# A change to a kernel

A Trainium2 kernel in Tile. Each change is traced through the code before it is run; then its result is given, and at the end why.

## The reference

~~~python
import math
import jax, jax.numpy as jnp
from jax import lax
import numpy as np
D_MODEL = 1024
BATCH = 1
SEQ = 2048
DEPTH = 1
D_MIX = D_MODEL
D_POOL = D_MIX // 2
D_SSM = D_MIX - D_POOL
POOL_WINDOWS = (2, 4, 8, 16)
N_POOL_GROUPS = len(POOL_WINDOWS)
POOL_GROUP = D_POOL // N_POOL_GROUPS
SSM_GROUP = 16
N_SSM_GROUPS = D_SSM // SSM_GROUP
SSM_STATE = 64
D_FF = -(-8 * D_MODEL // (3 * 256)) * 256
RMS_EPS = 1e-6
DT_MIN = 1e-3
DT_MAX = 1e-1
kernel_name = "hybrid_pool_s5_parallel_heads"
def rmsnorm(x, g):
    xf = x.astype(jnp.float32)
    y = xf * lax.rsqrt(jnp.mean(xf * xf, axis=-1, keepdims=True) + RMS_EPS)
    return y.astype(x.dtype) * g
def pool_mixer(u, w_pool, scale):
    b, l, _ = u.shape
    ug = u.astype(jnp.float32).reshape(b, l, N_POOL_GROUPS, POOL_GROUP)
    cs = jnp.cumsum(ug, axis=1)
    n_pos = jnp.arange(1, l + 1, dtype=jnp.float32)
    diffs = []
    for gi, w in enumerate(POOL_WINDOWS):
        c = cs[:, :, gi]
        lagged = jnp.pad(c, ((0, 0), (w, 0), (0, 0)))[:, :l]
        mean = (c - lagged) / jnp.minimum(n_pos, float(w))[None, :, None]
        diffs.append(mean - ug[:, :, gi])
    d = jnp.stack(diffs, axis=2)
    y = jnp.einsum('blgc,gcd->blgd', d, w_pool.astype(jnp.float32)).reshape(b, l, D_POOL)
    return (y * scale.astype(jnp.float32)).astype(u.dtype)
def _complex_affine_combine(e1, e2):
    a1r, a1i, b1r, b1i = e1
    a2r, a2i, b2r, b2i = e2
    ar = a2r * a1r - a2i * a1i
    ai = a2r * a1i + a2i * a1r
    br = a2r * b1r - a2i * b1i + b2r
    bi = a2r * b1i + a2i * b1r + b2i
    return ar, ai, br, bi
def ssm_mixer(u, lam_re, lam_im, log_dt, b_re, b_im, c_re, c_im, d_skip, w_glu, b_glu):
    f32 = jnp.float32
    bsz, l, _ = u.shape
    ug = u.astype(f32).reshape(bsz, l, N_SSM_GROUPS, SSM_GROUP)
    lr, li = lam_re.astype(f32), lam_im.astype(f32)
    dt = jnp.exp(log_dt.astype(f32))[:, None]
    mag = jnp.exp(lr * dt)
    abar_r = mag * jnp.cos(li * dt)
    abar_i = mag * jnp.sin(li * dt)
    den = lr * lr + li * li
    nr, ni = abar_r - 1.0, abar_i
    coef_r = (nr * lr + ni * li) / den
    coef_i = (ni * lr - nr * li) / den
    br, bi = b_re.astype(f32), b_im.astype(f32)
    bbar_r = coef_r[..., None] * br - coef_i[..., None] * bi
    bbar_i = coef_r[..., None] * bi + coef_i[..., None] * br
    bu_r = jnp.einsum('blgh,gph->blgp', ug, bbar_r)
    bu_i = jnp.einsum('blgh,gph->blgp', ug, bbar_i)
    a_r = jnp.broadcast_to(abar_r, (1, l, N_SSM_GROUPS, SSM_STATE))
    a_i = jnp.broadcast_to(abar_i, (1, l, N_SSM_GROUPS, SSM_STATE))
    _, _, s_r, s_i = lax.associative_scan(_complex_affine_combine, (a_r, a_i, bu_r, bu_i), axis=1)
    y = (jnp.einsum('blgp,ghp->blgh', s_r, c_re.astype(f32))
         - jnp.einsum('blgp,ghp->blgh', s_i, c_im.astype(f32))
         + d_skip.astype(f32) * ug).reshape(bsz, l, D_SSM)
    y = jax.nn.gelu(y)
    y = y * jax.nn.sigmoid(y @ w_glu.astype(f32) + b_glu.astype(f32))
    return y.astype(u.dtype)
def swiglu(h, w_gate, w_up, w_down):
    return (jax.nn.silu(h @ w_gate) * (h @ w_up)) @ w_down
def setup_inputs(seed: int = 0) -> dict:
    key = jax.random.key(seed)
    ks = jax.random.split(key, 24)
    f32 = jnp.float32
    nrm = lambda k, s, sc: jax.random.normal(k, s, f32) * sc
    res_scale = (2 * DEPTH) ** -0.5
    n_idx = jnp.arange(SSM_STATE, dtype=f32)
    lam_re = -0.5 + nrm(ks[5], (DEPTH, N_SSM_GROUPS, SSM_STATE), 0.01)
    lam_im = math.pi * n_idx[None, None, :] + nrm(ks[6], (DEPTH, N_SSM_GROUPS, SSM_STATE), 0.01)
    log_dt = jax.random.uniform(ks[7], (DEPTH, N_SSM_GROUPS), f32, math.log(DT_MIN), math.log(DT_MAX))
    return {
        "x": nrm(ks[0], (BATCH, SEQ, D_MODEL), 1.0),
        "norm_mix": 1.0 + nrm(ks[1], (DEPTH, D_MODEL), 0.02),
        "w_in": nrm(ks[2], (DEPTH, D_MODEL, D_MIX), D_MODEL ** -0.5),
        "w_pool": nrm(ks[3], (DEPTH, N_POOL_GROUPS, POOL_GROUP, POOL_GROUP), POOL_GROUP ** -0.5),
        "pool_scale": 1.0 + nrm(ks[4], (DEPTH, D_POOL), 0.02),
        "lam_re": lam_re,
        "lam_im": lam_im,
        "log_dt": log_dt,
        "b_re": nrm(ks[8], (DEPTH, N_SSM_GROUPS, SSM_STATE, SSM_GROUP), (2 * SSM_GROUP) ** -0.5),
        "b_im": nrm(ks[9], (DEPTH, N_SSM_GROUPS, SSM_STATE, SSM_GROUP), (2 * SSM_GROUP) ** -0.5),
        "c_re": nrm(ks[10], (DEPTH, N_SSM_GROUPS, SSM_GROUP, SSM_STATE), (2 * SSM_STATE) ** -0.5),
        "c_im": nrm(ks[11], (DEPTH, N_SSM_GROUPS, SSM_GROUP, SSM_STATE), (2 * SSM_STATE) ** -0.5),
        "d_skip": nrm(ks[12], (DEPTH, N_SSM_GROUPS, SSM_GROUP), 1.0),
        "w_glu": nrm(ks[13], (DEPTH, D_SSM, D_SSM), D_SSM ** -0.5),
        "b_glu": nrm(ks[14], (DEPTH, D_SSM), 0.01),
        "w_out": nrm(ks[15], (DEPTH, D_MIX, D_MODEL), D_MIX ** -0.5 * res_scale),
        "norm_ffn": 1.0 + nrm(ks[16], (DEPTH, D_MODEL), 0.02),
        "w_gate": nrm(ks[17], (DEPTH, D_MODEL, D_FF), D_MODEL ** -0.5),
        "w_up": nrm(ks[18], (DEPTH, D_MODEL, D_FF), D_MODEL ** -0.5),
        "w_down": nrm(ks[19], (DEPTH, D_FF, D_MODEL), D_FF ** -0.5 * res_scale),
        "norm_final": 1.0 + nrm(ks[20], (D_MODEL,), 0.02),
    }
def reference(x, norm_mix, w_in, w_pool, pool_scale, lam_re, lam_im, log_dt, b_re, b_im,
              c_re, c_im, d_skip, w_glu, b_glu, w_out, norm_ffn, w_gate, w_up, w_down,
              norm_final):
    h = x
    for i in range(DEPTH):
        u = rmsnorm(h, norm_mix[i]) @ w_in[i]
        u_pool, u_ssm = u[..., :D_POOL], u[..., D_POOL:]
        y_pool = pool_mixer(u_pool, w_pool[i], pool_scale[i])
        y_ssm = ssm_mixer(u_ssm, lam_re[i], lam_im[i], log_dt[i], b_re[i], b_im[i],
                          c_re[i], c_im[i], d_skip[i], w_glu[i], b_glu[i])
        h = h + jnp.concatenate([y_pool, y_ssm], axis=-1) @ w_out[i]
        h = h + swiglu(rmsnorm(h, norm_ffn[i]), w_gate[i], w_up[i], w_down[i])
    return rmsnorm(h, norm_final)
_drawn_inputs = setup_inputs
def setup_inputs(seed=0):
    import zlib
    import numpy as np
    out = dict(_drawn_inputs(seed))
    spreads = {}
    factors = {'norm_mix': 5.755,
     'pool_scale': 6.846,
     'lam_re': 64.0,
     'lam_im': 43.616,
     'log_dt': 44.56,
     'b_re': 61.28,
     'b_im': 62.256,
     'c_re': 62.248,
     'c_im': 61.488,
     'b_glu': 200.0,
     'norm_ffn': 16.771,
     'norm_final': 25.868}
    for name, (base, spread) in spreads.items():
        noise = np.random.default_rng([zlib.crc32(name.encode()), seed]).standard_normal(out[name].shape)
        drawn = base * np.exp(spread * noise) if base else spread * noise
        out[name] = __import__('jax').numpy.asarray(drawn.astype(out[name].dtype))
    for name, factor in factors.items():
        out[name] = (out[name] * factor).astype(out[name].dtype)
    return out
~~~

## The kernel

This version passes the check below. Parts that the changes do not touch are left out, as marked.

~~~python
import math
from collections import deque
from contextlib import ExitStack
import numpy as np
import concourse.bass as bass
import concourse.tile as tile
from concourse import mybir
from concourse._compat import with_exitstack
from concourse.masks import make_identity
F32 = mybir.dt.float32
F32R = mybir.dt.float32r
I32 = mybir.dt.int32
ALU = mybir.AluOpType
ACTF = mybir.ActivationFunctionType
MUL, ADD, SUB = ALU.mult, ALU.add, ALU.subtract
D = 1024
KD = D // 128
# ... lines 18 to 24 stand in the diff
        self.pool, self.free_ids, self.of = pool, deque(f"{tag}{i}" for i in range(n)), {}
        self.count = 0
    def __call__(self, shape, dt=F32):
# ... lines 28 to 34 left out
    def free(self, *ts):
        for t in ts:
            tag, _ = self.of.pop(id(t))
            self.free_ids.append(tag)
# ... lines 39 to 44 stand in the diff
    def _go(self, e, ap, a, b):
# ... lines 46 to 57 stand in the diff
        self.eng(e).tensor_tensor(out, a, b, op=op)
        self._cost(e, out)
    def ts(self, e, out, a, s0, s1, op0, op1=None):
        if op1 is None:
            self.eng(e).tensor_scalar(out, a, s0, None, op0=op0)
        else:
            self.eng(e).tensor_scalar(out, a, s0, s1, op0=op0, op1=op1)
        self._cost(e, out)
    def stt(self, e, out, a, s, b, op0, op1):
        self.eng(e).scalar_tensor_tensor(out=out, in0=a, scalar=s, in1=b, op0=op0, op1=op1)
        self._cost(e, out)
    def cp(self, e, out, a):
        self.eng(e).tensor_copy(out, a)
        self._cost(e, out)
    def act(self, out, a, func=ACTF.Copy, **kw):
        self.nc.scalar.activation(out=out, in_=a, func=func, **kw)
        self._go("a", out, 0.22, 0.83e-3)
# ... lines 75 to 84 stand in the diff
            s[0] = self.now if r is None else r
        except StopIteration:
            self.sides.remove(s)
    def poll(self):
# ... lines 89 to 94 stand in the diff
        n = 0
        while s in self.sides:
            self.poll()
            self.now += 0.25
            n += 1
            assert n < 4000, "a stream that cannot end"
    def until(self, cond):
        n = 0
        while not cond():
            self.poll()
            self.now += 0.25
            n += 1
            assert n < 4000, "a wait that cannot end"
    def run(self, gen):
# ... lines 109 to 111 left out
def hybrid_kernel(ctx: ExitStack, tc: tile.TileContext, x4, win, wpl, wglu, wout, wg, wu, wd, vecs, pinv,
                  prm, bep, bst, cst, dsk, out4):
    nc = tc.nc
    cpool = ctx.enter_context(tc.tile_pool(name="const", bufs=1))
    spool = ctx.enter_context(tc.tile_pool(name="slots", bufs=1))
    ppool = ctx.enter_context(tc.tile_pool(name="psum", bufs=1, space=bass.MemoryType.PSUM))
    dpool = ctx.enter_context(tc.tile_pool(name="dram", bufs=1, space=bass.MemoryType.DRAM))
    B, S, T = Slots(spool, "b", NB_), Slots(spool, "s", NS_), Slots(spool, "t", NT_)
    PS = Slots(ppool, "p", 8)
    fl = Flow(nc)
    tt, ts, stt, cp, act, mm = fl.tt, fl.ts, fl.stt, fl.cp, fl.act, fl.mm
    def bank():
        return PS([128, 512])
# ... lines 125 to 131 stand in the diff
    nwt = cpool.tile([128, 4, 4], F32, name="nwt")
    sgn = cpool.tile([128, 2], F32, name="sgn")
    psw = cpool.tile([128, 4], F32, name="psw")
    gmix, gffn, gfin = vec[:, 0:8], vec[:, 8:16], vec[:, 16:24]
    pscale, bglu = vec[:, 24:28], vec[:, 28:32]
# ... lines 137 to 140 left out
    def load(dst, src):
        nc.sync.dma_start(dst, src)
    def split(raw, hi, lo, g=None, e="v"):
        if g is None:
            act(hi, raw)
            tt(e, lo, raw, hi.bitcast(F32), SUB)
        else:
            act(hi, raw, scale=g)
            stt(e, lo, raw, g, hi.bitcast(F32), MUL, SUB)
    def sq_add(acc, src, first, e="g"):
        sq = S([128, 2, 512])
        act(sq, src, ACTF.Square)
        if first:
            return sq
        tt(e, acc, acc, sq, ADD)
        S.free(sq)
        return acc
    def rsqrt_cols(acc, idx, e="g"):
        s1 = T([128, 512])
        tt(e, s1, acc[:, 0, :], acc[:, 1, :], ADD)
        S.free(acc)
        yield max(fl.t["a"], fl.t[e]) + 0.5
        ps = bank()
        for j in range(4):
            mm(ps[:, j:j + 1], s1[:, j * 128:(j + 1) * 128], mean, True, True, 0.07)
        T.free(s1)
        a, y, h, hh = (nwt[:, i, :] for i in range(4))
        ts("v", a, ps[:, 0:4], EPS, None, ADD)
        PS.free(ps)
        ts("v", h.bitcast(I32), a.bitcast(I32), 1, None, ALU.logical_shift_right)
        ts("v", y.bitcast(I32), h.bitcast(I32), -1.0, float(0x5F3759DF), MUL, ADD)
        for i in range(3):
            tt("v", h, y, y, MUL)
            tt("v", h, h, a, MUL)
            ts("v", h, h, -0.5, 1.5, MUL, ADD)
            tt("v", rstd[:, idx, :] if i == 2 else y, y, h, MUL)
        yield fl.t["v"] + 1.5
    def rbank(idx):
        diag = T([128, 4, 128])
        for j in range(4):
            ts("v", diag[:, j, :], ident, rstd[:, idx, j:j + 1], None, MUL)
        yield fl.t["v"] + 0.3
        ps = bank()
        for j in range(4):
            mm(ps[:, j * 128:(j + 1) * 128], ones, diag[:, j, :], True, True, 0.22)
# ... lines 186 to 218 stand in the diff
        PS.free(ps)
        Rt[tb] = r
    def a_unit(key, tb, m, ps, last, after_q=None):
        hi, lo = whl[m]
        for q in range(4):
            xh, xl = xhl[key, tb, q]
            for i in range(2):
                k = 2 * q + i
                mm(ps, hi[:, k, :], xh[:, i, :], k == 0, False)
                mm(ps, hi[:, k, :], xl[:, i, :], False, False)
                mm(ps, lo[:, k, :], xh[:, i, :], False, k == 7)
            if last:
                S.free(*xhl.pop((key, tb, q)))
# ... lines 232 to 258 stand in the diff
        cur, prev = u, None
        for l in range(gi + 1):
            s = 1 << l
            yield from room(1, 3)
            nxt = S([128, 8, 128])
            hl = halo[:, gi, l, :]
            if s < 8:
                tt("g", nxt[:, s:8, :], cur[:, s:8, :], cur[:, 0:8 - s, :], ADD)
                tt("g", nxt[:, 0:s, 1:128], cur[:, 0:s, 1:128], cur[:, 8 - s:8, 0:127], ADD)
                tt("g", nxt[:, 0:s, 0], cur[:, 0:s, 0], hl[:, 8 - s:8], ADD)
            else:
                tt("g", nxt[:, :, 1:128], cur[:, :, 1:128], cur[:, :, 0:127], ADD)
                tt("g", nxt[:, :, 0], cur[:, :, 0], hl, ADD)
            if half == 0:
                cp("g", hl, cur[:, :, 127])
            if prev is not None:
                S.free(prev)
            cur = prev = nxt
            yield fl.t["g"] - 2.0
        if half == 0:
            tt("g", cur[:, :, 0:2], cur[:, :, 0:2], pin[:, gi], MUL)
        act(u, u, scale=float(w))
        tt("g", cur, cur, u, SUB)
# ... lines 282 to 306 stand in the diff
    def reduce_angle(a, n1):
        c1 = 6.28125
# ... lines 309 to 336 stand in the diff
        load(W[:, 0:3, :], prm)
        load(raw[:, 0:2], bep)
        bs = S([128, 2, 32, 16])
        load(bs, bst)
        cs_ = S([128, 2, 32, 16])
# ... lines 342 to 412 stand in the diff
        b_r, b_i = raw[:, 0], raw[:, 1]
        tt("g", raw[:, 2], cib, b_i, MUL)
        tt("g", bb[:, 0], crb, b_r, MUL)
        tt("g", bb[:, 0], bb[:, 0], raw[:, 2], SUB)
        tt("g", raw[:, 2], cib, b_r, MUL)
        tt("g", bb[:, 1], crb, b_i, MUL)
        tt("g", bb[:, 1], bb[:, 1], raw[:, 2], ADD)
# ... lines 420 to 435 stand in the diff
    def room(n, keep):
        while S.left() < n + keep:
            yield fl.now + 0.5
    def banks(n):
        while PS.left() < n + 2:
            yield fl.now + 0.5
    mats, tabs, made = {}, {}, set()
    def ssm_table(s, e, keep):
        yield from room(2, keep)
# ... lines 445 to 447 left out
        asn, acs = ss["asn"], ss["acs"]
        fs, fc = wide(asn[:, 0, q, :], 2, sh), wide(acs[:, 0, q, :], 2, sh)
# ... lines 450 to 462 left out
    def ssm_build(b, e, keep):
        yield from room(3, keep)
        pw, bb, bs, cs_ = ss["pw"], ss["bb"], ss["bs"], ss["cs"]
        Q = slice(4 * b, 4 * b + 4)
# ... lines 467 to 471 left out
        br, bi = wide(bb[:, 0, Q, :], 2, sh), wide(bb[:, 1, Q, :], 2, sh)
# ... lines 473 to 507 left out
        for h in range(2):
            ps = bank()
            for i in range(4):
                gg = 8 * b + 4 * h + i
                mm(ps[0:16, i * 128:i * 128 + 16], bs[:, 0, gg, :], cs_[:, 0, gg, :], True, True, 0.07)
                mm(ps[0:16, i * 128 + 16:(i + 1) * 128], bs[:, 0, gg, :],
# ... lines 514 to 516 left out
            tt("v", X[:, 4 * h:4 * h + 4, 0:16], pv[:, :, 0:16], ss["dd"][:, 8 * b + 4 * h:8 * b + 4 * h + 4, :], ADD)
# ... lines 518 to 520 left out
        for j in range(8):
            r = 7 - j
            load(T0[r * 16:(r + 1) * 16, :, 16 * j:128], X[:, :, 0:128 - 16 * j])
# ... lines 524 to 540 stand in the diff
            yield fl.now + 0.5
        GT, U = mats[b][0], Ut[b]
        yield from banks(2)
        pr, pi = bank(), bank()
        for q in range(2):
            for ri, ps in ((0, pr), (1, pi)):
                for e in range(2):
                    mm(ps[64 * e:64 * e + 64, q * 256:(q + 1) * 256],
                       GT[:, 2 * half + q, ri, 64 * e:64 * e + 64], U[:, 4 * half + 2 * q + e, :], True, True, 0.22)
        vin[s] = (pr, pi)
        if half:
            S.free(GT)
    def ssm_out(s, st):
        b, half = divmod(s, 2)
        CA, T0 = mats[b][1:]
        U = Ut[b]
        for h in range(2):
            yield from banks(1)
            ps = bank()
            for i in range(2):
                g = 2 * h + i
                o = ps[:, i * 256:(i + 1) * 256]
                mm(o, T0[:, 4 * half + g, :], U[:, 4 * half + g, :], True, False, 0.44)
                mm(o, CA[:, 4 * half + g].rearrange("p l h -> p (l h)"), st[:, g, :], False, True, 0.44)
            act(U[:, 4 * half + 2 * h:4 * half + 2 * h + 2, :], ps.rearrange("p (g c) -> p g c", g=2),
                ACTF.Gelu_apprx_tanh)
            PS.free(ps)
            yield
        S.free(st)
        made.add(s)
        if half:
            mats.pop(b)
            S.free(CA, T0)
    vin = {}
    def ssm_lane(keep):
        for s in range(8):
            if s == 0:
                yield from ssm_in(0)
            while s not in tabs or s not in vin:
                yield fl.now + 0.5
            yield from room(3, keep)
            w, tmp, st = S([128, 2, 512]), S([128, 2, 512]), S([128, 4, 256])
            tab, rho = tabs[s], ss["rho"]
            pr, pi = vin.pop(s)
            c, sn = (tab[:, i].rearrange("p q c -> p (q c)") for i in range(2))
            tt("v", w[:, 0], pr, c, MUL)
            tt("v", tmp[:, 0], pi, sn, MUL)
            tt("v", w[:, 1], pi, c, MUL)
            tt("v", tmp[:, 1], pr, sn, MUL)
            PS.free(pr, pi)
            tt("v", w[:, 0], w[:, 0], tmp[:, 0], ADD)
# ... lines 592 to 607 stand in the diff
                tt("v", tmp[:, 1], w[:, 1 - i], sn, MUL)
# ... lines 609 to 617 stand in the diff
        v = ys[b].rearrange("(g h) j a c -> j h g (a c)", h=16)
        for j in range(8):
            load(v[j], U[j * 16:(j + 1) * 16])
        B.free(U)
    def ssm_tables(keep):
        for s in range(8):
            while len(tabs) > 2:
# ... lines 625 to 633 stand in the diff
            yield from ssm_build(b, e, keep)
        T.free(ss["bb"])
        S.free(ss["pw"], ss["bs"], ss["cs"])
    def ssm_io():
        for b in range(4):
            yield from ssm_load_u(b)
            if b:
                while not {2 * b - 2, 2 * b - 1} <= made:
                    yield fl.now + 0.5
                ssm_store(b - 1)
        while not {6, 7} <= made:
            yield fl.now + 0.5
# ... lines 646 to 655 stand in the diff
        while late and (late[0][0] in Rt or len(late) > n):
            tb = late[0][0]
            if tb not in Rt:
                fl.drain(st_side[tb])
            a1_out(*late.popleft())
    def a1_out(tb, mi, ps):
# ... lines 662 to 675 stand in the diff
           Rt[tb].rearrange("p (j c) -> p j c", j=4), MUL)
        PS.free(ps)
# ... lines 678 to 684 stand in the diff
            hooks.setdefault((tb, mi), []).append(lambda: f(*a))
# ... lines 686 to 692 stand in the diff
        for gi in range(4):
# ... lines 694 to 732 stand in the diff
        wr = {}
        def wo_load(m):
            wr[m] = S([128, 8, 128])
# ... lines 736 to 742 stand in the diff
                wo[m] = (S([128, 8, 128], F32R), S([128, 8, 128], F32R))
            split(raw, *wo[m][:2])
            S.free(raw)
        def gl_load(i):
            wr["g", i] = S([128, 2, 4, 128])
            for k in range(2):
                load(wr["g", i][:, k], wglu[2 * i + k])
        def gl_split(i):
            raw = wr.pop(("g", i))
            gl[i] = (S([128, 2, 4, 128], F32R), S([128, 2, 4, 128], F32R))
            split(raw, *gl[i])
            S.free(raw)
        yr, yh = {}, {}
        def y_load(tb, i):
            t = yr[tb, i] = S([128, 2, 512])
            for k in range(2):
                kk = 2 * i + k
# ... lines 760 to 773 left out
        def glu(tb):
            zh = {}
            for m in range(4):
                ps = bank()
                wh, wl = gl[m // 2]
# ... lines 779 to 798 left out
        def y_ssm(tb, keep=2):
# ... lines 800 to 808 left out
        def y_pool(tb, keep=2):
# ... lines 810 to 817 left out
        def h_in(tb, keep=2):
# ... lines 819 to 822 left out
        def w_part(tb, m, ks, ps):
            hi, lo = wo[m][:2]
# ... lines 825 to 839 left out
        def h2_make(idx, tb):
            ps = yield from rbank(idx)
            for q in range(4):
                hi, lo = S([128, 2, 512], F32R), S([128, 2, 512], F32R)
# ... lines 844 to 857 left out
        def h_store(tb):
            for q in range(4):
                load(hs[tb][q], ht[tb, q])
                S.free(ht.pop((tb, q)))
        def b_weights():
# ... lines 863 to 865 left out
            for n, t in enumerate(todo + [None]):
                if t is not None:
                    (ld, _), i = pick(t)
                    yield from room(1, 4)
                    ld(i)
# ... lines 871 to 877 stand in the diff
                    sp(i)
        for p in pool_sides[:4]:
            fl.drain(p)
        wprep = fl.side(b_weights())
        yp = fl.side(y_pool(0, 3))
        fl.drain(yp)
        early = []
        for m in range(5):
            fl.until(lambda: m in wo)
            early.append(bank())
            yield from w_part(0, m, range(4), early[m])
        for p in prep + ssm:
# ... lines 890 to 896 stand in the diff
        fl.drain(hin)
        fin = {}
        fr, fw = {}, {}
        def f_load(f, which):
            t = fr[f, which] = S([128, 1024])
            load(t, {"g": wg, "u": wu, "d": wd}[which][f])
        def f_split(f, which):
            raw = fr.pop((f, which))
            if which == "d":
                t = B([128, 2, 8, 128], F32R)
# ... lines 907 to 909 left out
            split(raw.rearrange("p (k c) -> p k c", k=8), *fw[f, which][:2])
# ... lines 911 to 917 left out
        for tb in range(4):
            nxt = []
            for m in range(8):
                if tb < 3:
# ... lines 922 to 925 left out
                    elif m == 5:
                        nxt.append(fl.side(h_in(tb + 1)))
# ... lines 928 to 933 left out
                fl.until(lambda: m in wo)
# ... lines 935 to 937 left out
                    ps, ks = bank(), range(8)
                yield from w_part(tb, m, ks, ps)
# ... lines 940 to 946 stand in the diff
            for n in nxt:
                fl.drain(n)
# ... lines 949 to 953 left out
        def gu_unit(f, tb, last):
            pg, pu = bank(), bank()
            for ps, which in ((pg, "g"), (pu, "u")):
                hi, lo = fw[f, which]
# ... lines 958 to 976 left out
        def down(g, tbs):
            for tb in tbs:
                for m in range(8):
                    ps = bank()
                    for i in range(2):
                        f = 2 * g + i
                        dh, dl = fw[f, "d"][:2]
# ... lines 984 to 1012 left out
        def ffn(hh, tbs, nxt):
# ... lines 1014 to 1066 left out
            if nxt:
                fl.drain(fin["h2", nxt[0]])
# ... lines 1069 to 1076 left out
        for s in list(fl.sides):
            fl.drain(s)
    with tc.manual_schedule():
# ... lines 1080 to 1083 left out
        nc.vector.memset(sgn[0:64, 0:1], 1.0)
        nc.vector.memset(sgn[64:128, 0:1], -1.0)
        nc.vector.memset(sgn[0:64, 1:2], -1.0)
        nc.vector.memset(sgn[64:128, 1:2], 1.0)
        fl.run(main())
def _layout(i):
    c = np.ascontiguousarray
# ... lines 1091 to 1098 stand in the diff
    def par(a):
        ep = a.reshape(16, 2, 64).transpose(1, 2, 0).reshape(128, 16)
        return np.concatenate([ep, np.concatenate([a.T, a.T], 0)], 1)
    ldt = np.broadcast_to(i["log_dt"][0][:, None], (32, 64))
    prm = np.stack([par(i["lam_re"][0]), par(i["lam_im"][0]), par(ldt)], 1)
    br, bi, cr, ci = i["b_re"][0], i["b_im"][0], i["c_re"][0], i["c_im"][0]
    ep = lambda a: a.reshape(16, 2, 64, 16).transpose(1, 2, 0, 3).reshape(128, 16, 16)
    bep = np.stack([ep(br), ep(bi)], 1)
    pb = lambda a: a.transpose(1, 0, 2)
    pc = lambda a: a.transpose(2, 0, 1)
    cat = np.concatenate
    bst = np.stack([cat([pb(br), pb(bi)], 0), cat([pb(bi), pb(br)], 0)], 1)
    cst = np.stack([cat([pc(cr), pc(ci)], 0), cat([pc(ci), pc(cr)], 0)], 1)
# ... lines 1112 to 1121 left out
def kernel(**inputs):
# ... lines 1123 to 1126 left out
    for name, a in _layout({n: np.asarray(a) for n, a in inputs.items()}).items():
        arrays[f"in_{name}_dram"] = a
        args.append(nc.dram_tensor(f"in_{name}_dram", a.shape, mybir.dt.from_np(a.dtype), kind="ExternalInput").ap())
# ... lines 1130 to 1134 left out
~~~

## The check

Each version is built for the chip and then run in the instruction-level simulator with its race detector on. The run must end, and the outputs must be finite and agree with the reference within bounds. A version can fail by a data race, a semaphore race, a deadlock, NaN or inf, wrong values, a read of memory that it has not written, or a refusal by the build. The simulator fills memory that was never written with NaN and refuses most reads of bytes that still belong to an earlier tile. Tile gives a tile its slot at its first write; tiles of one tag take their slots in the order in which the code first writes them, while other ready work may be reordered; a deadlock over slots is found when the kernel is built.

## Change 1, to the kernel above

~~~diff
--- before.py
+++ after.py
@@ -18,7 +18,7 @@
 FF = 2816
 NF = FF // 128
 EPS = 1e-6
-NB_, NS_, NT_ = 3, 44, 8
+NB_, NS_, NT_ = 2, 46, 8
 MAGIC = 12582912.0
 class Slots:
     def __init__(self, pool, tag, n):
@@ -39,6 +39,7 @@
     def left(self):
         return len(self.free_ids)
 class Flow:
+    BACK = 4.0
     def __init__(self, nc):
         self.nc, self.now, self.sides = nc, 0.0, []
         self.t = {"v": 0.0, "a": 0.0, "g": 0.0}
@@ -46,12 +47,12 @@
         n = 1
         for s in ap.shape[1:]:
             n *= s
-        self.t[e] = max(self.t[e], self.now) + a + b * n
+        self.t[e] = max(self.t[e], self.now) + max(a + b * n, 0.2)
     def eng(self, e):
         return {"v": self.nc.vector, "g": self.nc.gpsimd}[e]
     def _cost(self, e, out):
         if e == "v":
-            self._go("v", out, 0.08, 1.04e-3)
+            self._go("v", out, 0.11, 1.04e-3)
         else:
             self._go("g", out, 0.1, 2.17e-3)
     def tt(self, e, out, a, b, op):
@@ -75,10 +76,14 @@
     def mm(self, out, l, r, start, stop, us=0.217):
         self.nc.tensor.matmul(out, l, r, start=start, stop=stop)
         self.now += us
-    def side(self, gen):
-        s = [self.now, gen]
-        self.sides.append(s)
+    def side(self, gen, kind="v"):
+        s = [self.now, gen, kind]
+        self.sides.insert(0 if kind is None else len(self.sides), s)
         return s
+    def late(self, kind):
+        if kind == "v":
+            return max(self.t["v"], self.t["a"]) > self.now + self.BACK
+        return kind == "g" and self.t["g"] > self.now + 6.0
     def _step(self, s):
         try:
             r = next(s[1])
@@ -89,6 +94,8 @@
         for s in list(self.sides):
             n = 0
             while s in self.sides and s[0] <= self.now and n < 4:
+                if self.late(s[2]):
+                    break
                 self._step(s)
                 n += 1
     def drain(self, s):
@@ -125,7 +132,7 @@
     ident = cpool.tile([128, 128], F32, name="ident")
     ones = cpool.tile([128, 128], F32, name="ones")
     mean = cpool.tile([128, 1], F32, name="mean")
-    vec = cpool.tile([128, 32], F32, name="vec")
+    vec = cpool.tile([128, 64], F32, name="vec")
     pin = cpool.tile([128, 4, 8, 2], F32, name="pin")
     halo = cpool.tile([128, 4, 4, 8], F32, name="halo")
     rstd = cpool.tile([128, 12, 4], F32, name="rstd")
@@ -186,33 +193,39 @@
         T.free(diag)
         return ps
     xraw, xhl, whl = {}, {}, {}
+    def need(n):
+        fl.until(lambda: S.left() >= n)
     def x_load(key, tb, q):
+        need(1)
         xraw[key, tb, q] = S([128, 2, 512])
         load(xraw[key, tb, q], x4[tb][:, 2 * q:2 * q + 2, :])
     xacc = {}
     def x_split(key, tb, q):
         raw = xraw.pop((key, tb, q))
+        need(3)
         hi, lo = S([128, 2, 512], F32R), S([128, 2, 512], F32R)
         for i in range(2):
             g = gmix[:, 2 * q + i:2 * q + i + 1]
             split(raw[:, i, :], hi[:, i, :], lo[:, i, :], g)
         if key == 1:
-            xacc[tb] = sq_add(xacc.get(tb), raw, q == 0)
+            xacc[tb] = sq_add(xacc.get(tb), raw, q == 0, "v" if tb in (3, 0) else "g")
         S.free(raw)
         xhl[key, tb, q] = (hi, lo)
     wraw = {}
     def w_load(m):
+        need(1)
         wraw[m] = S([128, 8, 128])
         load(wraw[m], win[m])
     def w_split(m):
         raw = wraw.pop(m)
+        need(2)
         hi, lo = S([128, 8, 128], F32R), S([128, 8, 128], F32R)
         split(raw, hi, lo)
         S.free(raw)
         whl[m] = (hi, lo)
     Rt = {}
     def stats_x(tb):
-        yield from rsqrt_cols(xacc.pop(tb), tb)
+        yield from rsqrt_cols(xacc.pop(tb), tb, "v" if tb in (3, 0) else "g")
         ps = yield from rbank(tb)
         r = T([128, 512])
         act(r, ps)
@@ -232,27 +245,26 @@
                 if after_q:
                     after_q(q)
             yield
-    def phase_a(key, ms, nxt, unit_done, hooks):
-        for tb in range(4):
+    ORD = {1: (1, 2, 3, 0), 2: (0, 1, 2, 3)}
+    def phase_a(key, ms, unit_done, hooks):
+        for n in range(4):
+            tb = ORD[key][n]
             for mi, m in enumerate(ms):
                 last = mi == 3
-                if mi == 0 and key == 1 and tb == 0:
-                    st = None
-                for h in hooks.get((tb, mi), []):
+                for h in hooks.get((n, mi), []):
                     h()
-                if last and (tb < 3 or nxt is not None):
-                    kk, tn = (key, tb + 1) if tb < 3 else (nxt, 0)
-                    x_split(kk, tn, 0)
-                    def after(q, kk=kk, tn=tn):
+                after = None
+                if last and n < 3:
+                    tn = ORD[key][n + 1]
+                    x_split(key, tn, 0)
+                    def after(q, tn=tn):
                         if q < 3:
-                            x_split(kk, tn, q + 1)
-                else:
-                    after = None
+                            x_split(key, tn, q + 1)
                 ps = bank()
-                yield from a_unit(key, tb, m, ps, last, after)
-                unit_done(tb, mi, ps)
+                yield from a_unit(key, tb, m, ps, last and not (key == 1 and n == 3), after)
+                unit_done(n, tb, mi, ps)
     ut = {}
-    wplhl = {}
+    wplt = {}
     def pool_unit(gi, half):
         u = ut.pop((gi, half))
         w = 2 << gi
@@ -282,25 +294,18 @@
         S.free(u)
         d = cur
         yield fl.t["g"] + 0.3
-        yield from room(2, 3)
-        dh, dl = S([128, 8, 128], F32R), S([128, 8, 128], F32R)
-        split(d, dh, dl)
-        S.free(d)
-        yield max(fl.t["v"], fl.t["a"]) + 0.3
-        wh, wl = wplhl["h"], wplhl["l"]
         for jb in range(2):
             tb = 2 * half + jb
+            yield from banks(1)
             ps = bank()
-            a, b = dh[:, 4 * jb:4 * jb + 4, :], dl[:, 4 * jb:4 * jb + 4, :]
-            mm(ps, wh[:, gi, :], a, True, False)
-            mm(ps, wh[:, gi, :], b, False, False)
-            mm(ps, wl[:, gi, :], a, False, True)
+            mm(ps, wplt["w"][:, gi, :], d[:, 4 * jb:4 * jb + 4, :], True, True, 0.86)
             y = T([128, 512])
             act(y, ps, scale=psw[:, gi:gi + 1])
             PS.free(ps)
             load(yps[gi][tb], y)
             T.free(y)
-        S.free(dh, dl)
+            yield
+        S.free(d)
     ss = {}
     def wide(ap, axis, shape):
         return ap.unsqueeze(axis).to_broadcast(shape)
@@ -309,28 +314,36 @@
         r = 2 * math.pi - c1
         c2 = float(np.float32(round(r * 2 ** 20) / 2 ** 20))
         c3 = r - c2
-        ts("v", n1, a, 1.0 / (2 * math.pi), MAGIC, MUL, ADD)
-        ts("v", n1, n1, -MAGIC, None, ADD)
+        k = n1[1]
+        n1 = n1[0]
+        ts("g", n1, a, 1.0 / (2 * math.pi), MAGIC, MUL, ADD)
+        ts("g", n1, n1, -MAGIC, None, ADD)
         for c in (c1, c2, c3):
-            stt("v", a, n1, -c, a, MUL, ADD)
-        ts("v", a, a, 3.1415925, -3.1415925, ALU.min, ALU.max)
+            ts("g", k, n1, c, None, MUL)
+            tt("g", a, a, k, SUB)
+            yield
+        ts("g", a, a, 3.1415925, -3.1415925, ALU.min, ALU.max)
     def exp_poly(dst, src, n1, r, p):
-        ts("v", r, src, -87.0, 88.0, ALU.max, ALU.min)
-        ts("v", n1, r, 1.0 / math.log(2.0), MAGIC, MUL, ADD)
-        ts("v", n1, n1, -MAGIC, None, ADD)
+        ts("g", r, src, -87.0, 88.0, ALU.max, ALU.min)
+        ts("g", n1, r, 1.0 / math.log(2.0), MAGIC, MUL, ADD)
+        ts("g", n1, n1, -MAGIC, None, ADD)
         hi = 0.693359375
-        stt("v", r, n1, -hi, r, MUL, ADD)
-        stt("v", r, n1, -(math.log(2.0) - hi), r, MUL, ADD)
-        ts("v", dst.bitcast(I32), n1, 127.0, 8388608.0, ADD, MUL)
-        ts("v", p, r, 1.0 / 5040, None, MUL)
-        for k in range(6, 0, -1):
-            stt("v", p, p, 1.0 / math.factorial(k), r, ADD, MUL)
-        stt("v", dst, p, 1.0, dst, ADD, MUL)
+        for c in (hi, math.log(2.0) - hi):
+            ts("g", p, n1, c, None, MUL)
+            tt("g", r, r, p, SUB)
+        yield
+        ts("g", dst.bitcast(I32), n1, 127.0, 8388608.0, ADD, MUL)
+        ts("g", p, r, 1.0 / 5040, 1.0 / 720, MUL, ADD)
+        for k in range(5, -1, -1):
+            tt("g", p, p, r, MUL)
+            ts("g", p, p, 1.0 / math.factorial(k), None, ADD)
+            yield
+        tt("g", dst, p, dst, MUL)
     def sincos(a, sn, cs):
         act(sn, a, ACTF.Sin)
         act(cs, a, ACTF.Sin, scale=0.5)
-        tt("v", cs, cs, cs, MUL)
-        ts("v", cs, cs, -2.0, 1.0, MUL, ADD)
+        tt("g", cs, cs, cs, MUL)
+        ts("g", cs, cs, -2.0, 1.0, MUL, ADD)
     def ssm_params():
         W = S([128, 20, 48])
         raw = S([128, 4, 16, 16])
@@ -342,71 +355,71 @@
         load(cs_, cst)
         ds = cpool.tile([16, 32], F32, name="ds")
         load(ds, dsk)
-        yield fl.now + 8
+        yield fl.now + 5
         lr, li, ld = W[:, 0], W[:, 1], W[:, 2]
         dt, ex, n1, r, p = W[:, 3], W[:, 4:6], W[:, 6:8], W[:, 8:10], W[:, 10:12]
         f = lambda t: t.rearrange("p a b -> p (a b)")[:, 0:64]
-        exp_poly(dt, ld, n1[:, 0], r[:, 0], p[:, 0])
-        yield fl.t["v"] - 4
+        yield from exp_poly(dt, ld, n1[:, 0], r[:, 0], p[:, 0])
         a = f(ex)
         th = W[:, 12]
-        tt("v", a[:, 0:48], lr, dt, MUL)
-        ts("v", a[:, 48:64], a[:, 0:16], 8.0, None, MUL)
-        tt("v", th, li, dt, MUL)
+        tt("g", a[:, 0:48], lr, dt, MUL)
+        ts("g", a[:, 48:64], a[:, 0:16], 8.0, None, MUL)
+        tt("g", th, li, dt, MUL)
+        yield from reduce_angle(th, (n1[:, 0], n1[:, 1]))
+        ang_, asc = S([128, 2, 512]), S([128, 2, 2, 16, 16])
+        ang, an1 = ang_[:, 0], ang_[:, 1]
+        asn, acs = asc[:, 0], asc[:, 1]
+        fa = lambda t: t.rearrange("p a b c -> p (a b c)")
+        tt("g", ang.rearrange("p (a q i) -> p a q i", a=2, i=16),
+           th[:, 0:16].unsqueeze(1).unsqueeze(3).to_broadcast([128, 2, 16, 16]),
+           vec[:, 32:64].rearrange("p (a i) -> p a i", a=2).unsqueeze(2).to_broadcast([128, 2, 16, 16]), MUL)
+        an2 = S([128, 512])
+        yield from reduce_angle(ang, (an1, an2))
+        S.free(an2)
         e = f(W[:, 13:15])
-        exp_poly(e, a, f(n1), f(r), f(p))
-        reduce_angle(th, n1[:, 0])
-        yield fl.t["v"] - 4
-        ang_, asc = S([128, 2, 2, 16, 16]), S([128, 2, 2, 16, 16])
-        ang, an1, asn, acs = ang_[:, 0], ang_[:, 1], asc[:, 0], asc[:, 1]
-        for i in range(16):
-            ts("v", ang[:, 0, :, i], th[:, 0:16], 8.0 * i, None, MUL)
-            ts("v", ang[:, 1, :, i], th[:, 0:16], 128.0 * i, None, MUL)
-        yield fl.t["v"] - 4
-        fa = lambda t: t.rearrange("p a b c -> p (a b c)")
-        reduce_angle(fa(ang), fa(an1))
-        yield fl.t["v"] - 4
+        yield from exp_poly(e, a, f(n1), f(r), f(p))
         sn, cs = W[:, 15], W[:, 16]
         sincos(th, sn, cs)
-        sincos(fa(ang), fa(asn), fa(acs))
+        sincos(ang, fa(asn), fa(acs))
         S.free(ang_)
         pw = S([128, 2, 48, 9])
         pr, pi = pw[:, 0], pw[:, 1]
         nc.vector.memset(pr[:, :, 0], 1.0)
         nc.vector.memset(pi[:, :, 0], 0.0)
-        tt("v", pr[:, :, 1], e[:, 0:48], cs, MUL)
-        tt("v", pi[:, :, 1], e[:, 0:48], sn, MUL)
-        yield fl.t["v"] - 4
+        tt("g", pr[:, :, 1], e[:, 0:48], cs, MUL)
+        tt("g", pi[:, :, 1], e[:, 0:48], sn, MUL)
+        yield
         nr, den, t1, cr, ci = W[:, 3], W[:, 4], W[:, 5], W[:, 6], W[:, 7]
         ni = pi[:, :, 1]
-        ts("v", nr, pr[:, :, 1], -1.0, None, ADD)
-        tt("v", den, lr, lr, MUL)
-        tt("v", t1, li, li, MUL)
-        tt("v", den, den, t1, ADD)
+        ts("g", nr, pr[:, :, 1], -1.0, None, ADD)
+        tt("g", den, lr, lr, MUL)
+        tt("g", t1, li, li, MUL)
+        tt("g", den, den, t1, ADD)
         nc.vector.reciprocal(den, den)
-        tt("v", cr, nr, lr, MUL)
-        tt("v", t1, ni, li, MUL)
-        tt("v", cr, cr, t1, ADD)
-        tt("v", cr, cr, den, MUL)
-        tt("v", ci, ni, lr, MUL)
-        tt("v", t1, nr, li, MUL)
-        tt("v", ci, ci, t1, SUB)
-        tt("v", ci, ci, den, MUL)
-        yield fl.t["v"] - 4
+        tt("g", cr, nr, lr, MUL)
+        tt("g", t1, ni, li, MUL)
+        tt("g", cr, cr, t1, ADD)
+        tt("g", cr, cr, den, MUL)
+        yield
+        tt("g", ci, ni, lr, MUL)
+        tt("g", t1, nr, li, MUL)
+        tt("g", ci, ci, t1, SUB)
+        tt("g", ci, ci, den, MUL)
         tmp = S([128, 2, 48, 4])
         for n in (1, 2, 4):
             o, i_ = slice(n + 1, 2 * n + 1), slice(1, n + 1)
             sh = [128, 48, n]
             br, bi = wide(pr[:, :, n], 2, sh), wide(pi[:, :, n], 2, sh)
             t0, t1_ = tmp[:, 0, :, 0:n], tmp[:, 1, :, 0:n]
-            tt("v", t0, pr[:, :, i_], br, MUL)
-            tt("v", t1_, pi[:, :, i_], bi, MUL)
-            tt("v", pr[:, :, o], t0, t1_, SUB)
-            tt("v", t0, pr[:, :, i_], bi, MUL)
-            tt("v", t1_, pi[:, :, i_], br, MUL)
-            tt("v", pi[:, :, o], t0, t1_, ADD)
+            tt("g", t0, pr[:, :, i_], br, MUL)
+            tt("g", t1_, pi[:, :, i_], bi, MUL)
+            tt("g", pr[:, :, o], t0, t1_, SUB)
+            yield
+            tt("g", t0, pr[:, :, i_], bi, MUL)
+            tt("g", t1_, pi[:, :, i_], br, MUL)
+            tt("g", pi[:, :, o], t0, t1_, ADD)
+            yield
         S.free(tmp)
-        yield fl.t["v"] - 4
         sh = [128, 16, 16]
         crb, cib = wide(cr[:, 0:16], 2, sh), wide(ci[:, 0:16], 2, sh)
         bb = T([128, 2, 16, 16])
@@ -420,16 +433,16 @@
         S.free(raw)
         yield fl.t["g"] - 2
         sh = [128, 32, 16]
-        ts("v", ci[:, 16:48], ci[:, 16:48], sgn[:, 1:2], None, MUL)
+        ts("g", ci[:, 16:48], ci[:, 16:48], sgn[:, 1:2], None, MUL)
         tt("g", bs[:, 1], bs[:, 1], wide(ci[:, 16:48], 2, sh), MUL)
         tt("g", bs[:, 0], bs[:, 0], wide(cr[:, 16:48], 2, sh), MUL)
         tt("g", bs[:, 0], bs[:, 0], bs[:, 1], ADD)
-        ts("v", cs_[:, 0], cs_[:, 0], sgn[:, 0:1], None, MUL)
+        ts("g", cs_[:, 0], cs_[:, 0], sgn[:, 0:1], None, MUL)
         dd = bs[0:16, 1]
         cp("g", dd, wide(ds, 2, [16, 32, 16]))
         tt("g", dd, dd, ident[0:16, 0:16].unsqueeze(1).to_broadcast([16, 32, 16]), MUL)
         rho = cpool.tile([128, 16], F32, name="rho")
-        cp("v", rho, e[:, 48:64])
+        cp("g", rho, e[:, 48:64])
         S.free(W)
         ss.update(pw=pw, bb=bb, bs=bs, cs=cs_, dd=dd, rho=rho, asn=asn, acs=acs, asc=asc)
         yield max(fl.t["g"], fl.t["v"])
@@ -524,17 +537,17 @@
         S.free(X)
         mats[b] = (GT, CA, T0)
         yield fl.now + 3
-    Ut = {}
+    Ut, usn = {}, [0] * 4
     def ssm_load_u(b):
-        while B.left() < 1:
-            yield fl.now + 1.0
+        while B.left() < 1 or usn[b] < 4:
+            yield fl.now + 0.5
         U = B([128, 8, 256])
         v = us[b].rearrange("(g h) j a c -> j h g (a c)", h=16)
         for j in range(8):
             r = 7 - j
             load(U[r * 16:(r + 1) * 16], v[j])
+        yield fl.now + (12 if b == 0 else 5)
         Ut[b] = U
-        yield fl.now + 5
     def ssm_in(s):
         b, half = divmod(s, 2)
         while b not in mats or b not in Ut:
@@ -592,16 +605,16 @@
             tt("v", w[:, 1], w[:, 1], tmp[:, 1], SUB)
             nc.gpsimd.memset(st[:, :, 0], 0.0)
             if s < 7:
-                fl.side(ssm_in(s + 1))
-            yield fl.t["v"] - 2
+                fl.side(ssm_in(s + 1), None)
+            yield
             for i in range(2):
                 for q in range(2):
                     z = w[:, i, q * 256:(q + 1) * 256]
                     nc.vector.tensor_tensor_scan(
                         out=z, data0=rho[:, 2 * s + q:2 * s + q + 1].to_broadcast([128, 256]), data1=z,
                         initial=0.0, op0=MUL, op1=ADD)
-                    fl.t["v"] += 0.6
-            yield fl.t["v"] - 2
+                    fl.t["v"] += 0.66
+            yield
             f = lambda t, e: t[64 * e:64 * e + 64].rearrange("p (q c) -> p q c", q=2)[:, :, 0:255]
             for i in range(2):
                 tt("v", tmp[:, 0], w[:, i], c, MUL)
@@ -609,9 +622,9 @@
                 for e in range(2):
                     tt("v", st[64 * i:64 * i + 64, e::2, 1:256], f(tmp[:, 0], e), f(tmp[:, 1], e),
                        ADD if i else SUB)
-                yield fl.t["v"] - 2
+                yield
             S.free(w, tmp, tabs.pop(s))
-            o = fl.side(ssm_out(s, st))
+            o = fl.side(ssm_out(s, st), None)
             o[0] = fl.t["v"] + 0.5
     def ssm_store(b):
         U = Ut.pop(b)
@@ -625,9 +638,10 @@
                 yield fl.now + 0.5
             yield from ssm_table(s, "g", keep)
         S.free(ss["asc"])
-    def ssm_prep(e, keep, streams):
+    def ssm_prep(e, keep, prep):
         yield from ssm_params()
-        streams.append(fl.side(ssm_tables(keep)))
+        prep[0][2] = "v"
+        prep.append(fl.side(ssm_tables(keep), "g"))
         for b in range(4):
             while len(mats) > 1:
                 yield fl.now + 0.5
@@ -646,10 +660,10 @@
         yield fl.t["a"] + 0.3
         ssm_store(3)
     late = deque()
-    def a1_done(tb, mi, ps):
+    def a1_done(n, tb, mi, ps):
         late.append((tb, mi, ps))
         a1_flush(4)
-        if tb == 3:
+        if n == 3:
             S.free(*whl.pop(4 + mi))
             w_split(3 - mi)
     def a1_flush(n):
@@ -662,14 +676,16 @@
         st = T([128, 512])
         tt("v", st, ps, Rt[tb], MUL)
         PS.free(ps)
+        usn[mi] += 1
         load(us[mi][:, 4 * (tb % 2):4 * (tb % 2) + 4, tb // 2, :], st.rearrange("p (j c) -> p j c", j=4))
         T.free(st)
     st_side = {}
     pool_sides = []
-    def a2_done(tb, mi, ps):
+    def a2_done(n, tb, mi, ps):
         half, jb = divmod(tb, 2)
         gi = 3 - mi
         if jb == 0:
+            need(1)
             ut[gi, half] = S([128, 8, 128])
         u = ut[gi, half]
         tt("v", u[:, 4 * jb:4 * jb + 4, :], ps.rearrange("p (j c) -> p j c", j=4),
@@ -678,7 +694,7 @@
         if mi == 3:
             T.free(Rt.pop(tb))
         if jb == 1:
-            pool_sides.append(fl.side(pool_unit(gi, half)))
+            pool_sides.append(fl.side(pool_unit(gi, half), "g"))
     def main():
         hooks = {}
         def at(tb, mi, f, *a):
@@ -686,7 +702,7 @@
         w_load(4)
         load(vec, vecs)
         for q in range(4):
-            x_load(1, 0, q)
+            x_load(1, 1, q)
         for m in (5, 6, 7):
             w_load(m)
         load(pin, pinv)
@@ -694,39 +710,37 @@
             nc.gpsimd.tensor_scalar(psw[:, gi:gi + 1], pscale[:, gi:gi + 1], 0.5 / (1 << gi), None, op0=MUL)
         w_split(4)
         for q in range(4):
-            x_split(1, 0, q)
-        st_side[0] = fl.side(stats_x(0))
+            x_split(1, 1, q)
+        st_side[1] = fl.side(stats_x(1), None)
+        fl.now += 7.0
         w_split(5)
         at(0, 1, w_split, 6)
         at(0, 2, w_split, 7)
-        for tb in range(4):
-            kk, tn = (1, tb + 1) if tb < 3 else (2, 0)
-            for q in range(4):
-                at(tb, 1 if q < 2 else 2, x_load, kk, tn, q)
-            if tb:
-                hooks.setdefault((tb, 0), []).insert(0, lambda tb=tb: st_side.__setitem__(tb, fl.side(stats_x(tb))))
-        prep = []
-        at(0, 1, lambda: prep.append(fl.side(ssm_prep("v", 5, prep))))
+        for n in range(4):
+            if n < 3:
+                for q in range(4):
+                    at(n, 2 if q < 2 else 3, x_load, 1, ORD[1][n + 1], q)
+            if n:
+                tb = ORD[1][n]
+                hooks.setdefault((n, 0), []).insert(0, lambda tb=tb: st_side.__setitem__(tb, fl.side(stats_x(tb), None)))
+        prep, ssm = [], []
+        at(0, 1, lambda: prep.append(fl.side(ssm_prep("v", 5, prep), "g")))
         for i in range(4):
             at(3, i, w_load, 3 - i)
         def wpl_load():
-            wplhl["raw"] = S([128, 4, 128])
-            load(wplhl["raw"], wpl)
-        def wpl_split():
-            t = S([128, 2, 4, 128], F32R)
-            wplhl.update(h=t[:, 0], l=t[:, 1], t=t)
-            split(wplhl["raw"], t[:, 0], t[:, 1])
-            S.free(wplhl.pop("raw"))
+            wplt["w"] = T([128, 4, 128])
+            load(wplt["w"], wpl)
         at(3, 2, wpl_load)
-        at(3, 3, wpl_split)
-        yield from phase_a(1, (4, 5, 6, 7), 2, a1_done, hooks)
+        at(3, 3, lambda: ssm.extend([fl.side(ssm_io(), None), fl.side(ssm_lane(2))]))
+        yield from phase_a(1, (4, 5, 6, 7), a1_done, hooks)
         a1_flush(0)
-        ssm = [fl.side(ssm_io()), fl.side(ssm_lane(2))]
         hooks.clear()
+        for q in range(4):
+            xhl[2, 0, q] = xhl.pop((1, 0, q))
         for tb in range(3):
             for q in range(4):
-                at(tb, 1 if q < 2 else 2, x_load, 2, tb + 1, q)
-        yield from phase_a(2, (3, 2, 1, 0), None, a2_done, hooks)
+                at(tb, 2 if q < 2 else 3, x_load, 2, tb + 1, q)
+        yield from phase_a(2, (3, 2, 1, 0), a2_done, hooks)
         for m in range(4):
             S.free(*whl.pop(m))
         wo, gl = {}, {}
@@ -736,7 +750,7 @@
             load(wr[m], wout[m])
         def wo_split(m):
             raw = wr.pop(m)
-            if m > 4:
+            if m > 5:
                 t = B([128, 2, 8, 128], F32R)
                 wo[m] = (t[:, 0], t[:, 1], t)
             else:
@@ -871,7 +885,7 @@
                 if n:
                     (_, sp), i = pick(todo[n - 1])
                     yield fl.now + 1.5
-                    if i > 4:
+                    if i > 5:
                         while B.left() < 1:
                             yield fl.now + 0.5
                     yield from room(2, 3)
@@ -890,7 +904,7 @@
             fl.drain(p)
         for p in pool_sides:
             fl.drain(p)
-        S.free(wplhl.pop("t"))
+        T.free(wplt.pop("w"))
         ysm = fl.side(y_ssm(0))
         hin = fl.side(h_in(0))
         fl.drain(ysm)
@@ -940,7 +954,7 @@
                 w_done(tb, m, ps)
                 if tb == 3:
                     ws_ = wo.pop(m)
-                    S.free(*ws_) if m <= 4 else B.free(ws_[2])
+                    S.free(*ws_) if m <= 5 else B.free(ws_[2])
             for i in range(4):
                 S.free(*yh.pop((tb, i)))
             fin[tb] = fl.side(h_finish(tb))
@@ -1091,8 +1105,10 @@
     x = i["x"].reshape(2, 128, 2, 4, 8, 128).transpose(0, 2, 5, 4, 3, 1).reshape(4, 128, 8, 512)
     cols = lambda w, k: w.reshape(k, 128, -1, 128).transpose(2, 1, 0, 3)
     vec = lambda v: v.reshape(-1, 128).T
+    steps = np.arange(16, dtype=np.float32)
     vecs = np.concatenate([vec(i["norm_mix"][0]), vec(i["norm_ffn"][0]), vec(i["norm_final"]),
-                           vec(i["pool_scale"][0]), vec(i["b_glu"][0])], 1)
+                           vec(i["pool_scale"][0]), vec(i["b_glu"][0]),
+                           np.broadcast_to(np.concatenate([8.0 * steps, 128.0 * steps]), (128, 32))], 1)
     pos = (np.arange(8)[:, None] + 8 * np.arange(2)[None, :] + 1).astype(np.float32)
     pinv = np.stack([np.float32(2 << g) / np.minimum(pos, np.float32(2 << g)) for g in range(4)]).astype(np.float32)
     pinv = np.broadcast_to(pinv, (128, 4, 8, 2))
~~~

### Trace

1. Hunks in order.
- `NB_, NS_, NT_ = 2, 46, 8`: one B slot fewer, two S slots more.
- `Flow`: `BACK`, a floor of 0.2 in `_go`, side kinds, `late`, and a break in `poll`.
- `vec` grows to 64 columns.
- `need(n)` in x and w loads and splits; squares and stats go to "v" for tb 3 and 0.
- `ORD`, `phase_a` and its callbacks; xhl of tb 0 is kept for key 2.
- `pool_unit`: one fp32 matmul, `wplt` in T, `banks(1)`.
- `reduce_angle`, `exp_poly`, `sincos`, `ssm_params` move to gpsimd, with a new `an2`.
- `usn` gates `ssm_load_u`; side kinds None; `ssm_io` and `ssm_lane` start at hook (3,3).
- `wo` 5 moves from B to S. `vecs` gains 32 columns.

2. Space. A B tile `[128, 8, 256]` is 8192 bytes, an S tile 4096. The change is -8192 + 8192, plus 128 bytes for `vec`. Growth is small, and the allocator's limit is not printed. `an2 = S([128, 512])` is 2048 bytes in a 4096 slot, and `wplt["w"]` is 4*128*4 = 2048 bytes, a T slot's size.

3. Can `need` re-enter a running generator? It calls `fl.until`, which polls sides. Callers are `x_load`, `x_split`, `w_load`, `w_split` and `a2_done`, all reached from `main` or hooks in `phase_a`, which is not in `sides`. No side calls them. Throttled sides resume because `until` and `drain` add 0.25 to `now`, so `late` turns false.

4. `ORD` for key 1. n=0 is tb 1: four `x_load(1, 1, q)` and splits precede it. `st_side[1]` is set. At n=0, mi 2 and 3 load tb 2; the hooks run before `x_split(key, tn, 0)`, so raw q0..3 exist. n=1 does the same for tb 3, n=2 for tb 0. At n=3, `last and not (key == 1 and n == 3)` is false, so the eight halves of tb 0 stay. Then `xhl[2, 0, q] = xhl.pop((1, 0, q))`. Key 2 begins at tb 0 and uses the same `gmix` scaling. tb 1 to 3 are loaded by the new hooks. The data match.

5. Does each tb have its Rt? `st_side` is set for tb 1, then 2, 3, 0. `a1_flush` drains `st_side[tb]` when more than four are late, and `a1_flush(0)` ends the phase. Key 2 reads Rt[0..3] afterwards and frees each at mi 3. `us[mi]` indices use real tb, not n.

6. T slots. At n=3: three Rt, one diag or s1, bb, wplt, one st: 7. In key 2: four Rt, bb, wplt, one y: 7. y is taken and freed with no yield between. Eight are enough.

7. Does anything read us before it is written? `ssm_io` now starts at (3,3), before the last flushes. `usn[mi] += 1` runs once per tb just before the store is issued in the same call, and `usn[b] < 4` holds the reader back. All four stores are therefore earlier in the program, and Tile orders the DRAM accesses. `Ut[b] = U` is set after the yield, so `ssm_in` waits longer; it does not read earlier.

8. B with two slots. `ssm_io` takes U0 and U1. After `ssm_store(0)` it goes on in the same step to `ssm_load_u(2)`, with the B slot free and `usn` full, so no `wo_split` can slip in between. The same holds for U3. After `ssm_store(2)` one slot is free for wo 6, and after `ssm_store(3)` one for wo 7. `if i > 5`, `if m > 5` and `m <= 5` agree. In the FFN, `down` uses two d tiles per group; whether a third is split ahead lies in lines left out. That stays an unresolved risk.

9. Parameter maths. The `ang` product has shapes `[128,1,16,1]` and `[128,2,1,16]` broadcast to `[128,2,16,16]`. `vec[:, 32:64]` holds 8i then 128i, and 24+4+4+32 = 64 columns. It gives the old values. `reduce_angle` writes k, then a-k; k is `n1[:, 1]` or `an2`, separate from n1. `an2` is freed after its last read and `ang_` after `sincos`. In `exp_poly`, p = r/5040 + 1/720, then k = 5 to 0 gives p*r + 1/k!, and the last product is p*dst: the same polynomial. The int32 write stays a multiple of 2^23 below 2^31. `e` (W 13-14) is computed before nr, den and t1 overwrite W 3-5. `yield from` is present at every generator call.

10. GpSimd operands. Every operand moved to "g" is an SBUF tile, W, pw, ang and cs_ among them. The Trainium skill bars gpsimd from PSUM. `ts("v", a, ps[:, 0:4], ...)` and `a1_out` stay on vector. The skill also warns that consecutive Pool instructions do not order the Q7 cores. The moved operations are same-partition, and Tile adds the semaphores in any case.

11. The pool matmul. lhsT is `[128,128]` fp32 and the moving operand `[128,4,128]` fp32 is 512 columns, one bank of 2048 bytes, start and stop both True. The Trainium skill gives 512 moving columns for all dtypes. `d` is F32 and is freed only after both jb. The wpl load is at (3,2), before any pool unit.

12. Banks. `early` holds five, leaving 3. `banks(1)` in `pool_unit` and `ssm_out` needs `left() >= 3`, met exactly once vin is freed. `ssm_in` needs 4, so `ssm_in(7)` must run before the fifth early bank. The lane costs about 11 us per s; it starts at the end of key 1, while key 2 alone is 16 units of about 5.2 us, followed by drains of the pool sides and the wait for wo. That suggests it is in time, but the model clock cannot be formed exactly from the printed lines.

13. S slots in key 2: whl 8, xhl 8, xraw 4, ssm static 4, mats 6, tabs 3, stalled pool units about 8: 41 of 46. `need(3)` can still be met, and the lane's and `ssm_out`'s releases need no room. A stall is not shown. wo 5 takes two S, which the two new slots cover.

14. Weighing. No wrong index, early free or unordered access was found. What remains is a builder stall: banks against `early`, or B with two slots in the unprinted FFN. The riskiest new access is the early read of `us`, closed by `B.left() < 1 or usn[b] < 4`. The forecast is a pass.

Verdict before the run: it passes the check (chance of passing: 72 in 100).

### Result

The version passed the check.

## Why change 1 passed

A near version produced NaN or inf:

~~~text
NonfiniteError: us0_76 has 16384 nan elements, 50%
~~~

From that version to this one:

~~~diff
--- before.py
+++ after.py
@@ -40,5 +40,5 @@
         return len(self.free_ids)
 class Flow:
-    BACK = 2.0
+    BACK = 4.0
     def __init__(self, nc):
         self.nc, self.now, self.sides = nc, 0.0, []
@@ -538,8 +538,8 @@
         mats[b] = (GT, CA, T0)
         yield fl.now + 3
-    Ut = {}
+    Ut, usn = {}, [0] * 4
     def ssm_load_u(b):
-        while B.left() < 1:
-            yield fl.now + 1.0
+        while B.left() < 1 or usn[b] < 4:
+            yield fl.now + 0.5
         U = B([128, 8, 256])
         v = us[b].rearrange("(g h) j a c -> j h g (a c)", h=16)
@@ -547,6 +547,6 @@
             r = 7 - j
             load(U[r * 16:(r + 1) * 16], v[j])
+        yield fl.now + (12 if b == 0 else 5)
         Ut[b] = U
-        yield fl.now + 5
     def ssm_in(s):
         b, half = divmod(s, 2)
@@ -677,4 +677,5 @@
         tt("v", st, ps, Rt[tb], MUL)
         PS.free(ps)
+        usn[mi] += 1
         load(us[mi][:, 4 * (tb % 2):4 * (tb % 2) + 4, tb // 2, :], st.rearrange("p (j c) -> p j c", j=4))
         T.free(st)
~~~

The weakest place is the early start of `ssm_io`. Its side is now added by `at(3, 3, ...)`, as kind `None` at the front of the list. At that point late key-1 results, those of tb 0 among them, may still wait in `late` for `Rt[0]`. The kernel before the change created `ssm_io` only after `a1_flush(0)`, so every `us` store already stood earlier in the program.

`while B.left() < 1 or usn[b] < 4` replaces that protection. `usn[mi] += 1` runs once per tb, in the same call as the store to `us[mi]`, so four counts mean that all four stores have been issued. The DRAM dependency then orders the load.

The near version lacks the gate, and its message names `us0_76` with 16384 NaN elements, 50%. One `v[j]` load covers 128 * 2 * 128 = 32768 elements. The store index `tb // 2` picks a, and `4 * (tb % 2)` picks the j range. With tb 0 last, j = 0 holds tb 2 in a = 1 and nothing in a = 0: exactly 16384. The message does not name the load, so this pair is likely. A dependency can only bind a load to stores that stand before it. That rule rests on the code and is borne out by the message. The changes of `BACK` and of the yields were not run separately.

On a chip. No chip run of this version is shown, and a pass in the simulator leaves that open.

The trace in hindsight. Step 7 decided it: it named the early reader, the counter and the store issued in the same call. Step 13 undercounts: "41 of 46" omits the lane's `w, tmp, st`, three slots, so its own list comes to 44. At 44 only two slots are left, so "`need(3)` can still be met" holds only after a release: `x_split` must wait for one before it takes its pair. Its conclusion, "A stall is not shown", still stands. Step 12's timing of the lane was an estimate, and step 8's FFN doubt rested on left-out lines. The pass settles both, and the slot doubt, for the build. Whether the sums are tight at any moment is not shown.

To carry over. When a reader generator is started earlier than the flush of its producers, check for a count of stores already issued, per buffer, that gates its first load. Slot room alone does not place the stores before the load.
